# A change to a kernel

A Trainium2 kernel in raw Bass. Each change is traced through the code before it is run; then its result is given, and at the end why.

## The inputs

From the reference program:

~~~python
D_MODEL = 1024
BATCH = 1
SEQ = 256
DEPTH = 2
D_FF = 2816
NORM_EPS = 1e-6
HY_WIDTH = D_MODEL // 4
HY_ORDER = 2
HY_SHORT = 3
HY_BANDS = 16
HY_EMB = 1 + 2 * HY_BANDS
HY_FILTER_HIDDEN = 64
HY_FAST_DECAY_PCT = 0.3
HY_SLOW_DECAY_PCT = 1.5
HY_DECAY_TARGET = 1e-2
HY_DECAY_SHIFT = 0.0
HY_IN = (HY_ORDER + 1) * HY_WIDTH
MLA_HEADS = 4
MLA_QK_NOPE = 128
MLA_QK_ROPE = 64
MLA_V_HEAD = 128
MLA_Q_LORA = D_MODEL // 4
MLA_KV_LORA = D_MODEL // 8
MLA_WIDTH = MLA_HEADS * MLA_V_HEAD
ROPE_BASE = 10000.0
Q_BLOCK = 128
GLA_HEADS = 4
GLA_WIDTH = D_MODEL // 4
GLA_KEY = GLA_WIDTH // 2
GLA_DK = GLA_KEY // GLA_HEADS
GLA_DV = GLA_WIDTH // GLA_HEADS
GLA_GATE_RANK = 16
GLA_GATE_NORM = 16.0
GLA_CHUNK = 64
MIX_WIDTH = HY_WIDTH + MLA_WIDTH + GLA_WIDTH
IN_SPLITS = (HY_IN, MLA_Q_LORA, MLA_KV_LORA, MLA_QK_ROPE, GLA_KEY, GLA_KEY, GLA_WIDTH, GLA_GATE_RANK, GLA_GATE_RANK, GLA_WIDTH)
IN_WIDTH = sum(IN_SPLITS)
kernel_name = 'hybrid_hyena_mla_gla_macaron_encoder'
~~~

The reference program's inputs, by name, type and shape:

~~~text
x: float32 [1, 256, 1024]
ffn1_norm: float32 [2, 1024]
ffn1_w_gate: float32 [2, 1024, 2816]
ffn1_w_up: float32 [2, 1024, 2816]
ffn1_w_down: float32 [2, 2816, 1024]
mix_norm: float32 [2, 1024]
w_in: float32 [2, 1024, 2016]
hy_conv_w: float32 [2, 3, 768]
hy_conv_b: float32 [2, 768]
hy_filt_w1: float32 [2, 33, 64]
hy_filt_b1: float32 [2, 64]
hy_filt_freq1: float32 [2, 64]
hy_filt_w2: float32 [2, 64, 64]
hy_filt_b2: float32 [2, 64]
hy_filt_freq2: float32 [2, 64]
hy_filt_w3: float32 [2, 64, 1024]
hy_skip: float32 [2, 2, 256]
hy_out_norm: float32 [2, 256]
mla_q_norm: float32 [2, 256]
mla_w_uq: float32 [2, 256, 768]
mla_kv_norm: float32 [2, 128]
mla_w_ukv: float32 [2, 128, 1024]
mla_out_norm: float32 [2, 512]
gla_w_gate_fwd: float32 [2, 16, 128]
gla_b_gate_fwd: float32 [2, 128]
gla_w_gate_bwd: float32 [2, 16, 128]
gla_b_gate_bwd: float32 [2, 128]
gla_head_norm: float32 [2, 64]
w_out: float32 [2, 1024, 1024]
ffn2_norm: float32 [2, 1024]
ffn2_w_gate: float32 [2, 1024, 2816]
ffn2_w_up: float32 [2, 1024, 2816]
ffn2_w_down: float32 [2, 2816, 1024]
final_norm: float32 [1024]
~~~

## The kernel

This version passes the check below. Parts that the changes do not touch are left out, as marked.

~~~python
from contextlib import ExitStack
import math
import numpy as np
import concourse.bass as bass
from concourse import mybir
F32 = mybir.dt.float32
F32R = mybir.dt.float32r
U8 = mybir.dt.uint8
ACT = mybir.ActivationFunctionType
ALU = mybir.AluOpType
AX = mybir.AxisListType
P = 128
SEQ, D, FF, DEPTH = 256, 1024, 2816, 2
T = SEQ // P
KD = D // P
CH = FF // 256
RING = 3
SLOT = 4 * 512
FFN_SLOTS = 3 * CH
MIX = FFN_SLOTS
MIX_SLOTS = 15
FFN2 = MIX + MIX_SLOTS
SLOTS = FFN2 + FFN_SLOTS
S_G3, S_G2, S_G1, S_G4, S_UQN, S_UQR, S_UKV, S_WO = (MIX + n for n in (0, 2, 4, 6, 8, 9, 10, 11))
assert SLOTS % RING == 0 and CH % 2 == 1
HYW, HYE, HYF = 256, 33, 64
H, DN, DR, DV = 4, 128, 64, 128
GDK, GDV = 32, 64
LEVELS = 8
EPS = 1e-6
MLA_SCALE = float(DN + DR) ** -0.5
(C_G1, C_GM, C_G2, C_QN, C_KVN, C_GO, C_W0, C_W1, C_W2, C_CB, C_BG, C_FB1, C_FF1, C_FB2, C_FF2,
 NPAR) = np.cumsum([0, 8, 8, 8, 2, 1, 8, 6, 6, 6, 6, 2, 1, 1, 1, 1]).tolist()
I_D, I_CQ, I_M, I_H, I_G, I_EPS, I_POW, NCST = (128 + np.cumsum([0, 2, 4, 2, 2, 8, 8, 8])).tolist()
F_WIN, F_Z, F_W1, F_W2, F_W3, F_DFT, F_SKIP, NFIL = np.cumsum([0, 1024, 256, 64, 64, 1024, 768, 512]).tolist()
T_SS, T_R, T_S4, T_R4, T_SM, T_RM, T_SH, T_RH, T_S8, T_R8, T_MX, T_RS, T_RR, NST = np.cumsum(
    [0, 4, 2, 4, 4, 2, 2, 2, 2, 8, 8, 8, 8, 8]).tolist()
TWO_PI_A, TWO_PI_B = 6.28125, 2029.0 / 2 ** 20
TWO_PI_C = 2 * math.pi - TWO_PI_A - TWO_PI_B
ROUND = 1.5 * 2 ** 23
PI_F = 3.1415925
Y_TILES = [(0, 1), (2, 3), (4, 5), (6, 7)]
Y_BANKS = [5, 4, 5, 4]
TAP_BANKS = [5, 6, 4, 7]
NORMS = 3
TURNS = 4
LINKS = {"dve": 24, "pool": 49, "act": 2, "pool_start": 4}
class Mark:
    def __init__(self, sem, per):
        self.sem, self.per = sem, per
    def at(self, l, v=1):
        return l * self.per + v
def pos(n):
    return (n + 1) % RING
def build(nc, x_d, w_d, par_d, cst_d, fil_d, gate_d, dft_d, rope_d, mask_d, fin_d, out_d):
    with ExitStack() as ctx:
        def sb(name, shape, dt=F32):
            return ctx.enter_context(nc.sbuf_tensor(name, shape, dt))
        def mark(name, per):
            return Mark(ctx.enter_context(nc.semaphore(name)), per)
        raw = [sb(f"w_raw{i}", [P, 4, 512]) for i in range(RING)]
        WH = [sb(f"w_high{i}", [P, 4, 512], F32R) for i in range(RING)]
        WL = [sb(f"w_low{i}", [P, 4, 512], F32R) for i in range(RING)]
        x = sb("x", [P, T, D])
        xn = sb("x_normed", [P, T, D])
        XH = sb("xT_high", [P, KD, SEQ], F32R)
        XL = sb("xT_low", [P, KD, SEQ], F32R)
        sg = sb("silu_gate", [P, 2, SEQ])
        hid = sb("hidden", [P, 2, SEQ])
        HHB = [sb(f"hT_high{i}", [P, 2, SEQ], F32R) for i in range(2)]
        HLB = [sb(f"hT_low{i}", [P, 2, SEQ], F32R) for i in range(2)]
        HH, HL = HHB[0], HLB[0]
        diag = sb("diag_rstd", [P, T, P])
        KVH = sb("kvT_high", [P, SEQ], F32R)
        KVL = sb("kvT_low", [P, SEQ], F32R)
        par_next = sb("par_next", [P, DEPTH, NPAR])
        par = sb("par", [P, NPAR])
        cst = sb("constants", [P, NCST])
        ident = cst[:, 0:P]
        st = sb("statistics", [P, NST])
        dft = sb("dft", [P, T, 512])
        idft = sb("inverse_dft", [P, 4, SEQ])
        rope = sb("rope", [P, 2, T, DR])
        mask = sb("level_masks", [P, LEVELS - 1, P], U8)
        wg = sb("gate_weights", [P, 2, P])
        KA = sb("filter_re", [P, 2, 512])
        KI = sb("filter_im", [P, 2, 512])
        KB = sb("filter_nyquist", [P, 512])
        scratch = sb("mixer_scratch", [P, 16896])
        cols = [0]
        def view(*dims, at=None):
            n = int(np.prod(dims))
            a = cols[0] if at is None else at
            if at is None:
                cols[0] += n
            v = scratch[:, a:a + n]
            if len(dims) == 2:
                v = v.rearrange("p (a b) -> p a b", b=dims[1])
            if len(dims) == 3:
                v = v.rearrange("p (a b c) -> p a b c", b=dims[1], c=dims[2])
            return v
        QN, QR, KN = view(H, SEQ), view(H, SEQ), view(H, SEQ)
        VM = view(T, H * DV)
        PE_ = view(H, SEQ)
        PT = view(2, H, P)
        AD = view(H, T, P)
        AC = view(H, T, P)
        Y = view(4, SEQ)
        TT = view(4, SEQ)
        filter_cols = cols[0]
        KR = view(SEQ)
        QK = view(2, SEQ)
        G = view(4, SEQ)
        Z = scratch[:, cols[0]:cols[0] + 4 * SEQ].rearrange("p (a b c) -> p a b c", a=2, b=2)
        QKL = [view(2, SEQ), view(2, SEQ)]
        VG, RG = view(T, 256), view(T, 256)
        C = view(4, SEQ)
        NV = view(3, T, 256)
        KT = view(2, T, DR)
        assert cols[0] <= 16896, cols[0]
        fil = scratch[:, 0:NFIL]
        at = NFIL
        H1, H2 = view(SEQ, at=at), view(SEQ, at=at + SEQ)
        ARG, TURN = view(SEQ, at=at + 2 * SEQ), view(SEQ, at=at + 3 * SEQ)
        HW = view(2, T, 512, at=at + 4 * SEQ)
        HS = view(T, 512, at=at + 4 * SEQ + 2048)
        HD = view(T, 512, at=at + 4 * SEQ + 3072)
        assert at + 4 * SEQ + 4096 <= filter_cols
        PS = ctx.enter_context(nc.psum_tensor("psum", [P, 8, 512], F32))
        s_in0, s_in1, s_cst, s_par0, s_par1, s_in = (mark(n, 0) for n in (
            "x_first_half", "x_second_half", "identity_landed", "params_landed", "next_params_landed", "constants_landed"))
        landed = [mark(f"slot_landed{i}", SLOTS // RING * 16) for i in range(RING)]
        s_hi, s_lo, s_used = mark("slot_high", SLOTS), mark("slot_low", SLOTS), mark("slot_used", SLOTS)
        s_par, s_mask = mark("params_copied", 1), mark("masks_made", 0)
        s_fil1, s_fil = mark("filter_mlp_landed", 16), mark("filter_pack_landed", 64)
        s_x = mark("x_updated", 4 * NORMS)
        s_ss, s_rstd, s_dg = mark("squares_summed", 4 * NORMS), mark("rstd", 2 * NORMS), mark("rstd_diagonal", 2 * NORMS)
        s_sum = mark("bank_summed", 3 * NORMS)
        s_tr, s_xh, s_xl = (mark(n, 4 * TURNS) for n in ("turned", "turned_high", "turned_low"))
        s_silu, s_h, s_hh, s_hl = (mark(n, 4 * CH) for n in ("silu", "hidden_done", "hT_high_done", "hT_low_done"))
        s_gain, s_y, s_out = mark("final_gain", 0), mark("final_normed", 0), mark("out_landed", 0)
        f_mm, f_arg, f_sin = mark("filter_mm", 2), mark("sine_argument", 2), mark("sine", 2)
        f_w3, f_hw, f_hs = mark("filter_taps", 4), mark("taps_windowed", 4), mark("taps_summed", 1)
        k_mm, k_ev = mark("filter_dft", 5), mark("filter_dft_copied", 5)
        c_base, c_conv, c_tr, c_nat = mark("conv_centre", 6), mark("conv_done", 6), mark("conv_turned", 3), mark("conv_natural", 3)
        g_qk, g_in, g_z, g_az = mark("gla_qk", 1), mark("gate_in", 1), mark("gate_mm", 1), mark("gate_logits", 1)
        g_ln, g_g0 = mark("gate_log", 1), mark("gate_exponents", 1)
        g_e, g_lq, g_gu = mark("level_exp", LEVELS), mark("level_qk", LEVELS), mark("level_exponents", LEVELS - 1)
        g_ls, g_la = mark("level_scores", LEVELS + 1), mark("level_scores_kept", LEVELS + 1)
        g_vr = mark("gla_vr", 2)
        g_o, g_sq, g_s8, g_r8, g_y, g_r = (mark(n, 1) for n in ("gla_out", "gla_squares", "gla_sums", "gla_rstd", "gla_y", "gla_silu"))
        q_ss, q_r, q_n, q_kt, q_kr = (mark(n, 1) for n in ("latent_squares", "latent_rstd", "latent_normed", "k_rope_products", "k_rope"))
# ... lines 153 to 163 left out
        def linker(e, name):
            linked[name] = 0
            def link(l, ins):
                linked[name] += 1
                ins.then_inc(chain[name].sem, 1)
                e.wait_ge(chain[name].sem, chain[name].at(l, linked[name]))
            return link
        def hold(e, name):
            e.sem_inc(s_step[name].sem, 1)
        def used(l, n):
            return s_used.at(l, n + RING + 1)
        block = ctx.enter_context(nc.Block())
        @block.sync
        def _(e):
            def fetch(n, p):
                src = w_d[bass.ds(n, 1), :, :].rearrange("s p n -> (s p) n")
                e.dma_start(raw[p][:].rearrange("p a b -> p (a b)"), src).then_inc(landed[p].sem, 16)
            def stream(first, last):
                with e.Fori(first, last) as i:
                    for u in range(RING):
                        e.wait_ge(s_lo.sem, (i - 1) * RING + u + 1)
                        fetch(i * RING + u, pos(u))
            for t, m in ((0, s_in0), (1, s_in1)):
                e.dma_start(x[:, t, :], x_d[t * P:(t + 1) * P, :]).then_inc(m.sem, 16)
            for n in range(RING):
                fetch(n, pos(n))
            stream(1, FFN_SLOTS // RING // 2)
            for dst, src in ((dft[:].rearrange("p a b -> p (a b)"), dft_d[:, 0:1024]),
                             (idft[:].rearrange("p a b -> p (a b)"), dft_d[:, 1024:2048]),
# ... lines 193 to 195 left out
            e.wait_ge(s_lo.sem, DEPTH * SLOTS - RING + 1)
            e.dma_start(raw[pos(0)][:].rearrange("p a b -> p (a b)"), w_d[0]).then_inc(landed[pos(0)].sem, 16)
            e.wait_ge(s_x.sem, s_x.at(DEPTH - 1, 12))
            e.dma_start(C.rearrange("p a b -> p (a b)"), fin_d.rearrange("(a d) -> a d", a=1).to_broadcast([P, D])).then_inc(s_in.sem, 16)
# ... lines 200 to 206 left out
        def _(e):
# ... lines 208 to 210 left out
            def rstd(l, m, v, src, dst, inv, n, done):
                e.wait_ge(m.sem, m.at(l, v))
                a, b = st[:, src:src + n], st[:, dst:dst + n]
                link(l, e.tensor_tensor(b, a, cst[:, inv:inv + n], ALU.mult))
                link(l, e.tensor_tensor(b, b, cst[:, I_EPS:I_EPS + n], ALU.add))
                e.tensor_tensor(b, b, cst[:, I_POW:I_POW + n], ALU.pow).then_inc(done.sem, 1)
            def x_rstd(l, j, link=link):
                for t in range(T):
                    r = st[:, T_R + t:T_R + t + 1]
                    e.wait_ge(s_ss.sem, s_ss.at(l, 4 * j + 2 * t + 1))
                    link(l, e.tensor_tensor(r, st[:, T_SS + 2 * t:T_SS + 2 * t + 1], cst[:, I_D:I_D + 1], ALU.add))
                    e.wait_ge(s_ss.sem, s_ss.at(l, 4 * j + 2 * t + 2))
                    link(l, e.tensor_tensor(r, r, st[:, T_SS + 2 * t + 1:T_SS + 2 * t + 2], ALU.add))
                    e.tensor_tensor(r, r, cst[:, I_POW:I_POW + 1], ALU.pow).then_inc(s_rstd.sem, 1)
            def levels(l, b):
                B = 1 << b
# ... lines 227 to 229 left out
                sb_, pf, sf, pb_ = g
                def add(to, side, of, oside, i, last=False):
                    o = of[:, :, oside, i:i + 1].to_broadcast([P, n, B])
                    return e.tensor_tensor(to[:, :, side, :], to[:, :, side, :], o, ALU.add)
                link(l, add(sf, 0, pf, 1, B - 1))
                link(l, add(pb_, 1, sb_, 0, 0))
                link(l, add(pf, 1, pf, 0, B - 1))
                add(sb_, 0, sb_, 1, 0).then_inc(g_gu.sem, 1)
            x_rstd(0, 0, linker(e, "pool_start"))
            with e.Fori(0, DEPTH) as l:
                e.wait_ge(s_x.sem, s_x.at(l, 4))
                for rows_, a, b in ((HYF, F_Z, F_DFT), (P, F_WIN, F_Z), (P, F_DFT, F_SKIP), (1, F_SKIP, NFIL)):
                    src = fil_d[bass.ds(l, 1), 0:rows_, a:b].rearrange("s p n -> (s p) n")
                    e.dma_start(fil[0:rows_, a:b], src).then_inc((s_fil1 if a == F_Z else s_fil).sem, 16)
                e.dma_start(wg[64:96, :, :].rearrange("p a b -> p (a b)"), gate_d[bass.ds(l, 1), :, :].rearrange("s p n -> (s p) n")).then_inc(s_fil.sem, 16)
                x_rstd(l, 1)
                for o in range(2):
                    for p in range(T):
# ... lines 248 to 250 left out
                        link(l, e.tensor_tensor(HD[:, p, o * 256:(o + 1) * 256], a, b, ALU.subtract))
                e.tensor_tensor(HS[0:1, 0, :], HS[0:1, 0, :], fil[0:1, F_SKIP:F_SKIP + 512], ALU.add).then_inc(f_hs.sem, 1)
                rstd(l, q_ss, 1, T_S4, T_R4, I_CQ, 4, q_r)
                e.wait_ge(q_kt.sem, q_kt.at(l))
                e.tensor_tensor(xn[:, :, 640:704], KT[:, 0], KT[:, 1], ALU.add).then_inc(q_kr.sem, 1)
                e.wait_ge(h_pr.sem, h_pr.at(l, 1))
                e.tensor_tensor(Y, Y, TT, ALU.add).then_inc(h_y.sem, 1)
                e.wait_ge(a_qt.sem, a_qt.at(l))
                e.tensor_tensor(xn[:, :, 768:1024], TT[:, 0:2, :], TT[:, 2:4, :], ALU.add).then_inc(a_qr.sem, 1)
                levels(l, 0)
                e.wait_ge(h_pr.sem, h_pr.at(l, 2))
                e.tensor_tensor(Y, Y, TT, ALU.add).then_inc(h_y.sem, 1)
                levels(l, 1)
                levels(l, 2)
# ... lines 265 to 276 left out
        def _(e):
# ... lines 278 to 281 left out
            def hi(l, n, occ=None):
                p, k = (pos(n), n // RING + 1) if occ is None else occ
                e.wait_ge(landed[p].sem, l * landed[p].per + k * 16)
                e.wait_ge(s_used.sem, l * SLOTS + n + 1)
                e.activation(WH[p][:], raw[p][:], ACT.Copy).then_inc(s_hi.sem, 1)
            def squares(l, j):
                for t in range(T):
                    for n in range(2):
                        q, c = 2 * t + n, T_SS + 2 * t + n
                        e.wait_ge(s_x.sem, s_x.at(l, 4 * j + 1 + q))
                        e.activation(xn[:, t, n * 512:(n + 1) * 512], x[:, t, n * 512:(n + 1) * 512], ACT.Square,
                                     accum_out=st[:, c:c + 1]).then_inc(s_ss.sem, 1)
            def turned_high(l, j, g, bank, tiles, col):
                e.wait_ge(s_tr.sem, s_tr.at(l, 4 * j + g + 1))
                for n, k in enumerate(tiles):
                    r = e.activation(XH[:, k, :], PS[:, bank, n * SEQ:(n + 1) * SEQ], ACT.Copy, scale=par[:, col + k:col + k + 1])
                r.then_inc(s_xh.sem, 1)
            def norm(l, j, turn, col, slot):
                if j:
                    hi(l, slot)
                    squares(l, j)
                e.wait_ge(s_par.sem, s_par.at(l))
                for g in range(4):
                    turned_high(l, turn, g, g, (2 * g, 2 * g + 1), col)
                hi(l, slot + 1)
            def silu(l, q, f, pr, slot):
                e.wait_ge(s_used.sem, used(l, slot))
                e.activation(sg[:, f, :], PS[:, 4 + 2 * pr + f, 0:SEQ], ACT.Silu).then_inc(s_silu.sem, 1)
            def ht_high(l, q, f, pr):
                e.wait_ge(s_h.sem, s_h.at(l, 2 * q + f + 1))
                e.activation(HHB[pr][:, f, :], hid[:, f, :], ACT.Copy).then_inc(s_hh.sem, 1)
            def sine(l, n, dst):
                e.wait_ge(f_arg.sem, f_arg.at(l, n + 1))
                e.activation(dst[0:HYF], ARG[0:HYF], ACT.Sin).then_inc(f_sin.sem, 1)
            def ffn(l, f, base, j, turn, col):
                norm(l, j, turn, col, base)
                hi(l, base + 2); hi(l, base + 3)
                def chunk(c, pr):
                    q = f * CH + (c - 1)
                    for h in range(2):
                        silu(l, q, h, 1 - pr, base + h if c is first else base + 3 * c - 4 + h)
                        if c is not first:
                            hi(l, base + 3 * c - 1 + h, (pos(base + 2 + h), base // RING + c - 1 + (2 + h) // RING + 1))
                        ht_high(l, q, h, 1 - pr)
                    hi(l, base + 3 * c + 1, (pos(base + 1), base // RING + c + 1))
                first = 1
                chunk(first, 1)
                if f == 0:
                    sine(l, 0, H1)
                with e.Fori(0, (CH - 3) // 2) as i:
                    chunk(i * 2 + 2, 0)
                    chunk(i * 2 + 3, 1)
                chunk(CH - 1, (CH - 1) % 2)
                q, pr = f * CH + CH - 1, (CH - 1) % 2
                silu(l, q, 0, pr, base + FFN_SLOTS - 4)
                hi(l, base + FFN_SLOTS - 1)
                ht_high(l, q, 0, pr)
                silu(l, q, 1, pr, base + FFN_SLOTS - 3)
                ht_high(l, q, 1, pr)
                if f == 0:
                    sine(l, 1, H2)
            def copy(dst, src, m=None, **kw):
                r = e.activation(dst, src, ACT.Copy, **kw)
                if m is not None:
                    r.then_inc(m.sem, 1)
            def conv_centre(tile, bank, dst):
                e.activation(C[:, dst, :], PS[:, bank, 0:SEQ], ACT.Identity, scale=par[:, C_W1 + tile:C_W1 + tile + 1],
                             bias=par[:, C_CB + tile:C_CB + tile + 1]).then_inc(c_base.sem, 1)
            def natural(l, n, which, bank):
                e.wait_ge(c_tr.sem, c_tr.at(l, n))
                copy(NV[:, which].rearrange("p a b -> p (a b)"), PS[:, bank, :], c_nat)
            def level_exp(l, b):
                B = 1 << b
                if b == 0:
                    e.wait_ge(g_g0.sem, g_g0.at(l))
                else:
                    e.wait_ge(g_gu.sem, g_gu.at(l, b))
                    e.wait_ge(g_lq.sem, g_lq.at(l, b))
                for n in range(2):
                    first = G[:, 2 * n:2 * n + 1, 0:1]
                    src = bass.AP(first.tensor, first.offset, [first.ap[0], [2 * B, SEQ // (2 * B)], [SEQ + B, 2], [1, B]])
                    dst = sg[:, n, :].rearrange("p (a w b) -> p a w b", w=2, b=B)
                    r = e.activation(dst, src, ACT.Exp)
                r.then_inc(g_e.sem, 1)
            def probs(l, s):
                e.wait_ge(a_mx.sem, a_mx.at(l, s + 1))
                if s:
                    e.wait_ge(a_pt.sem, a_pt.at(l, s))
                for h in range(H):
                    c = T_MX + 4 * s + h
                    r = e.activation(PE_[:, h, :], PS[:, 4 + 2 * s + h // 2, (h % 2) * SEQ:(h % 2 + 1) * SEQ], ACT.Exp,
                                     scale=MLA_SCALE, bias=st[:, c:c + 1], accum_out=st[:, T_RS + 4 * s + h:T_RS + 4 * s + h + 1])
                r.then_inc(a_p.sem, 1)
            def probs_turned(l, s):
                e.wait_ge(a_pt.sem, a_pt.at(l, s + 1))
                if s:
                    e.wait_ge(a_o.sem, a_o.at(l, s))
                copy(PT.rearrange("p a h c -> p (a h c)"), PS[:, 4 + 2 * s:6 + 2 * s, :], a_pte)
# ... lines 380 to 383 left out
            with e.Fori(0, DEPTH) as l:
# ... lines 385 to 468 left out
                e.wait_ge(g_o.sem, g_o.at(l))
                e.activation(sg[:].rearrange("p a b -> p (a b)"), PS[:, 7, :], ACT.Square).then_inc(g_sq.sem, 1)
                e.activation(RG, RG, ACT.Silu).then_inc(g_r.sem, 1)
                hi(l, S_WO + 3)
                turned_high(l, 2, 3, Y_BANKS[3], Y_TILES[3], C_GO)
# ... lines 474 to 477 left out
        def _(e):
            link = linker(e, "dve")
            def lo(l, n, p=None):
                p = pos(n) if p is None else p
                e.wait_ge(s_hi.sem, s_hi.at(l, n + 1))
                e.tensor_tensor(WL[p][:], raw[p][:], WH[p][:].bitcast(F32), ALU.subtract).then_inc(s_lo.sem, 1)
            def turned_low(l, j, g, bank, tiles, col):
                e.wait_ge(s_xh.sem, s_xh.at(l, 4 * j + g + 1))
                for n, k in enumerate(tiles):
                    r = e.scalar_tensor_tensor(out=XL[:, k, :], in0=PS[:, bank, n * SEQ:(n + 1) * SEQ], scalar=par[:, col + k:col + k + 1],
                                               in1=XH[:, k, :].bitcast(F32), op0=ALU.mult, op1=ALU.subtract)
                r.then_inc(s_xl.sem, 1)
            def diagonal(l, j, t):
                e.wait_ge(s_rstd.sem, s_rstd.at(l, 2 * j + t + 1))
                e.tensor_scalar(diag[:, t, :], ident, st[:, T_R + t:T_R + t + 1], float(D) ** 0.5, ALU.mult, ALU.mult).then_inc(s_dg.sem, 1)
            def norm_low(l, turn, col):
                for g in range(4):
                    turned_low(l, turn, g, g, (2 * g, 2 * g + 1), col)
            def gate(l, q, f, pr):
                e.wait_ge(s_silu.sem, s_silu.at(l, 2 * q + f + 1))
                e.tensor_tensor(hid[:, f, :], sg[:, f, :], PS[:, 4 + 2 * pr + f, SEQ:2 * SEQ], ALU.mult).then_inc(s_h.sem, 1)
            def ht_low(l, q, f, pr):
                e.wait_ge(s_hh.sem, s_hh.at(l, 2 * q + f + 1))
                e.tensor_tensor(HLB[pr][:, f, :], hid[:, f, :], HHB[pr][:, f, :].bitcast(F32), ALU.subtract).then_inc(s_hl.sem, 1)
            def update(l, slot, scale, j):
                for t in range(T):
                    for n in range(2):
                        if t * n:
                            if j != 0:
                                diagonal(l, j + 1, 0)
                            e.wait_ge(s_used.sem, used(l, slot))
                        else:
                            e.wait_ge(s_sum.sem, s_sum.at(l, 3 * j + 2 * t + n + 1))
                        xs = x[:, t, n * 512:(n + 1) * 512]
                        e.scalar_tensor_tensor(out=xs, in0=PS[:, t * 2 + n, :], scalar=scale, in1=xs, op0=ALU.mult, op1=ALU.add).then_inc(s_x.sem, 1)
                if j != 0:
                    diagonal(l, j + 1, 1)
            def argument(l, n, bank, b, f):
                e.wait_ge(f_mm.sem, f_mm.at(l, n + 1))
                a, t = ARG[0:HYF], TURN[0:HYF]
                link(l, e.tensor_scalar(a, PS[0:HYF, bank, 0:SEQ], par[0:HYF, b:b + 1], par[0:HYF, f:f + 1], ALU.add, ALU.mult))
                link(l, e.tensor_scalar(t, a, 1 / (2 * math.pi), ROUND, ALU.mult, ALU.add))
                link(l, e.tensor_scalar(t, t, -ROUND, None, ALU.add))
                for c in (TWO_PI_A, TWO_PI_B, TWO_PI_C):
                    link(l, e.scalar_tensor_tensor(out=a, in0=t, scalar=-c, in1=a, op0=ALU.mult, op1=ALU.add))
                e.tensor_scalar(a, a, PI_F, -PI_F, ALU.min, ALU.max).then_inc(f_arg.sem, 1)
            def ffn(l, f, base, j, turn, col):
                norm_low(l, turn, col)
                lo(l, base + 1)
                lo(l, base + 2); lo(l, base + 3)
                def chunk(c, pr):
                    q = f * CH + (c - 1)
                    for h in range(2):
                        gate(l, q, h, 1 - pr)
                        if c is not first:
                            lo(l, base + 3 * c - 1 + h, pos(base + 2 + h))
                        ht_low(l, q, h, 1 - pr)
                    lo(l, base + 3 * c + 1, pos(base + 1))
                first = 1
                if f == 0:
                    argument(l, 0, 7, C_FB1, C_FF1)
                chunk(first, 1)
                with e.Fori(0, (CH - 3) // 2) as i:
                    chunk(i * 2 + 2, 0)
                    chunk(i * 2 + 3, 1)
                chunk(CH - 1, (CH - 1) % 2)
                q, pr = f * CH + CH - 1, (CH - 1) % 2
                gate(l, q, 0, pr)
                lo(l, base + FFN_SLOTS - 1)
                ht_low(l, q, 0, pr)
                gate(l, q, 1, pr)
                ht_low(l, q, 1, pr)
                if f == 0:
                    argument(l, 1, 7, C_FB2, C_FF2)
                    lo(l, S_G3)
                else:
                    lo(l, SLOTS)
                update(l, base + FFN_SLOTS - 1, 0.5, 2 * f)
            def taps(l, n, tile, bank, dst):
                e.wait_ge(c_base.sem, c_base.at(l, n))
                link(l, e.scalar_tensor_tensor(out=C[:, dst, 1:SEQ], in0=PS[:, bank, 0:SEQ - 1], scalar=par[:, C_W0 + tile:C_W0 + tile + 1],
                                               in1=C[:, dst, 1:SEQ], op0=ALU.mult, op1=ALU.add))
                e.scalar_tensor_tensor(out=C[:, dst, 0:SEQ - 1], in0=PS[:, bank, 1:SEQ], scalar=par[:, C_W2 + tile:C_W2 + tile + 1],
                                       in1=C[:, dst, 0:SEQ - 1], op0=ALU.mult, op1=ALU.add).then_inc(c_conv.sem, 1)
            def level_qk(l, b):
                e.wait_ge(g_e.sem, g_e.at(l, b + 1))
                if b >= 2:
                    e.wait_ge(g_ls.sem, g_ls.at(l, b))
                e.tensor_tensor(QKL[b % 2], QK, sg[:], ALU.mult).then_inc(g_lq.sem, 1)
            def level_keep(l, b, bank=0):
                e.wait_ge(g_ls.sem, g_ls.at(l, b + 2))
                if b == 0:
                    e.wait_ge(g_la.sem, g_la.at(l, 1))
                hold(e, "dve")
                m = mask[:, b, :]
                m = bass.AP(m.tensor, m.offset, [m.ap[0], [0, H], [0, T], [1, P]])
                e.copy_predicated(AD, m, PS[:, bank:bank + 4, 0:256].rearrange("p h (t c) -> p h t c", t=T)).then_inc(g_la.sem, 1)
            def score_max(l, s):
                e.wait_ge(a_s.sem, a_s.at(l, s + 1))
                c = T_MX + 4 * s
                link(l, e.tensor_reduce(st[:, c:c + 4], PS[:, 4 + 2 * s:6 + 2 * s, :].rearrange("p b (h k) -> p (b h) k", h=2), AX.X, ALU.max))
                e.tensor_scalar(st[:, c:c + 4], st[:, c:c + 4], -MLA_SCALE, None, ALU.mult).then_inc(a_mx.sem, 1)
            def attended(l, s):
                e.wait_ge(a_o.sem, a_o.at(l, s + 1))
                a, b = T_RS + 4 * s, T_RR + 4 * s
                link(l, e.reciprocal(st[:, b:b + 4], st[:, a:a + 4]))
                r = st[:, b:b + 4]
                r = bass.AP(r.tensor, r.offset, [r.ap[0], [1, H], [0, DV]])
                e.tensor_tensor(xn[:, s, 256:768].rearrange("p (h d) -> p h d", h=H), PS[:, 4 + 2 * s, :].rearrange("p (h d) -> p h d", h=H),
                                r, ALU.mult).then_inc(a_oe.sem, 1)
            def products(l, o, b):
                e.wait_ge(h_u.sem, h_u.at(l, o + 1))
                if o:
                    e.wait_ge(h_inv.sem, h_inv.at(l, o))
                c = slice(o * 256, (o + 1) * 256)
                ur = PS[:, b, :].rearrange("p (m n) -> p m n", m=2)
                ui = PS[:, b + 1, :].rearrange("p (m n) -> p m n", m=2)
                e.tensor_tensor(Y[:, 0:2, :], ur, KA[:, :, c], ALU.mult)
                e.scalar_tensor_tensor(out=TT[:, 0:2, :], in0=ui, scalar=-1.0, in1=KI[:, :, c], op0=ALU.mult, op1=ALU.mult)
                e.tensor_tensor(Y[:, 2, :], ui[:, 0, :], KB[:, c], ALU.mult)
                e.tensor_tensor(Y[:, 3, :], ui[:, 1, :], KA[:, 1, c], ALU.mult)
                e.tensor_tensor(TT[:, 2:4, :], ur, KI[:, :, c], ALU.mult).then_inc(h_pr.sem, 1)
            def gated(l, o, b):
                e.wait_ge(h_inv.sem, h_inv.at(l, o + 1))
                dst = NV[:, 0] if o == 0 else xn[:, :, 0:256]
                e.tensor_tensor(dst, PS[:, b, :].rearrange("p (t n) -> p t n", t=T), NV[:, 1 + o], ALU.mult).then_inc(h_z.sem, 1)
            e.wait_ge(s_in0.sem, 16)
            e.sem_inc(s_x.sem, 2)
# ... lines 606 to 611 left out
            with e.Fori(0, DEPTH) as l:
# ... lines 613 to 616 left out
                def window(o, p):
                    e.wait_ge(f_w3.sem, f_w3.at(l, o * 2 + p + 1))
                    e.tensor_tensor(HW[:, o, p, :], PS[:, TAP_BANKS[o * 2 + p], :], fil[:, F_WIN + p * 512:F_WIN + (p + 1) * 512],
                                    ALU.mult).then_inc(f_hw.sem, 1)
# ... lines 621 to 659 left out
                e.scalar_tensor_tensor(out=G[:, 1, :], in0=Z[:, 1, 0, :], scalar=-1 / 16, in1=Z[:, 0, 0, :], op0=ALU.mult, op1=ALU.add)
                e.scalar_tensor_tensor(out=G[:, 0, :], in0=Z[:, 1, 1, :], scalar=-1 / 16, in1=Z[:, 0, 1, :], op0=ALU.mult, op1=ALU.add).then_inc(g_g0.sem, 1)
                lo(l, S_G4 + 1)
                for n in range(4):
# ... lines 664 to 671 left out
                def rp(n, a, b):
                    r = rope[:, n, :, a:b]
                    return bass.AP(r.tensor, r.offset, [r.ap[0], [DR, T], [0, H], [1, b - a]])
# ... lines 675 to 706 left out
                level_keep(l, 5)
                lo(l, S_WO + 2)
                attended(l, 1)
                level_qk(l, 7)
# ... lines 711 to 718 left out
                e.wait_ge(g_sq.sem, g_sq.at(l))
                e.tensor_reduce(st[:, T_S8:T_S8 + 8], sg[:].rearrange("p t (h d) -> p (t h) d", d=GDV), AX.X, ALU.add).then_inc(g_s8.sem, 1)
                e.wait_ge(g_r8.sem, g_r8.at(l))
                r8 = st[:, T_R8:T_R8 + 8]
                r8 = bass.AP(r8.tensor, r8.offset, [r8.ap[0], [1, 8], [0, GDV]])
                og = hid[:].rearrange("p t (h d) -> p (t h) d", d=GDV)
                link(l, e.tensor_tensor(og, PS[:, 7, :].rearrange("p (n d) -> p n d", d=GDV), r8, ALU.mult))
                e.wait_ge(g_r.sem, g_r.at(l))
                e.tensor_tensor(xn[:, :, 768:1024], hid[:], RG, ALU.mult).then_inc(g_y.sem, 1)
                lo(l, S_WO + 3)
                turned_low(l, 2, 3, Y_BANKS[3], Y_TILES[3], C_GO)
                lo(l, FFN2)
                update(l, S_WO + 3, 1.0, 1)
                ffn(l, 1, FFN2, 2, 3, C_G2)
# ... lines 733 to 736 left out
            for t in range(T):
                for n in range(2):
                    c = slice(n * 512, (n + 1) * 512)
                    e.scalar_tensor_tensor(out=xn[:, t, c], in0=x[:, t, c], scalar=st[:, T_R + t:T_R + t + 1], in1=gain[:, c],
                                           op0=ALU.mult, op1=ALU.mult).then_inc(s_y.sem, 1)
        @block.tensor
        def _(e):
            e.sem_inc(s_used.sem, RING)
            def passes(out, ah, al, bh, bl, start, stop):
                e.matmul(out, ah, bh, start=start, stop=False)
                e.matmul(out, ah, bl, start=False, stop=False)
                return e.matmul(out, al, bh, start=False, stop=stop)
            def turn_group(l, j, g, bank, tiles):
                for n, k in enumerate(tiles):
                    for t in range(T):
                        r = e.transpose(PS[:, bank, n * SEQ + t * P:n * SEQ + (t + 1) * P], xn[:, t, k * P:(k + 1) * P], ident)
                r.then_inc(s_tr.sem, 1)
            def norm(l, j, turn):
                for t in range(T):
                    e.wait_ge(s_dg.sem, s_dg.at(l, 2 * j + t + 1))
                    for k in range(KD):
                        if t == 0 and k == 6:
                            e.wait_ge(s_x.sem, s_x.at(l, 4 * j + 4))
                        r = e.matmul(PS[:, k // 2, (k % 2) * SEQ + t * P:(k % 2) * SEQ + (t + 1) * P], x[:, t, k * P:(k + 1) * P], diag[:, t, :],
                                     start=True, stop=True)
                        if t == 1 and k % 2:
                            r.then_inc(s_tr.sem, 1)
            def x_tile(l, turn, k, first):
                if first and k % 2 == 0:
                    e.wait_ge(s_xl.sem, s_xl.at(l, 4 * turn + k // 2 + 1))
            def rows(l, turn, n, half, width, banks, inc=None):
                p = pos(n)
                e.wait_ge(s_lo.sem, s_lo.at(l, n + 1))
                for t in range(T):
                    for kk in range(4):
                        k = half * 4 + kk
                        x_tile(l, turn, k, t == 0)
                        r = passes(PS[:, banks[t], 0:width], XH[:, k, t * P:(t + 1) * P], XL[:, k, t * P:(t + 1) * P],
                                   WH[p][:, kk, 0:width], WL[p][:, kk, 0:width], k == 0, k == KD - 1)
                    if inc is not None and t == 0:
                        r.then_inc(inc.sem, 1)
                return r
            def columns(l, turn, n, half, tiles):
                p = pos(n)
                e.wait_ge(s_lo.sem, s_lo.at(l, n + 1))
                for kk in range(4):
                    k = half * 4 + kk
                    x_tile(l, turn, k, True)
                    for c, b in tiles:
                        r = passes(PS[:, b, 0:SEQ], WH[p][:, kk, c:c + P], WL[p][:, kk, c:c + P], XH[:, k, :], XL[:, k, :], k == 0, k == KD - 1)
                return r
            def down(l, n, p, q, pr, first, last, f):
                e.wait_ge(s_lo.sem, s_lo.at(l, n + 1))
                order = [(h, t) for t in range(T) for h in range(2)] if last else [(h, t) for h in range(2) for t in range(T)]
                for h, t in order:
                    if t == 0:
                        e.wait_ge(s_hl.sem, s_hl.at(l, 2 * q + h + 1))
                    for m in range(2):
                        r = passes(PS[:, t * 2 + m, :], HHB[pr][:, h, t * P:(t + 1) * P], HLB[pr][:, h, t * P:(t + 1) * P],
                                   WH[p][:, h * 2 + m, :], WL[p][:, h * 2 + m, :], first and h == 0, last and h == 1)
                        if last and h == 1 and t * m == 0:
                            r.then_inc(s_sum.sem, 1)
                r.then_inc(s_used.sem, 1)
            def gate_up(l, turn, n, p, half, pr, first):
                e.wait_ge(s_lo.sem, s_lo.at(l, n + 1))
                for g in range(2):
                    for k in range(KD):
                        if first:
                            x_tile(l, turn, k, g == 0)
                        a = slice((k % 2) * 256 + g * P, (k % 2) * 256 + (g + 1) * P)
                        r = passes(PS[:, 4 + 2 * pr + half, g * SEQ:(g + 1) * SEQ], WH[p][:, k // 2, a], WL[p][:, k // 2, a],
                                   XH[:, k, :], XL[:, k, :], k == 0, k == KD - 1)
                r.then_inc(s_used.sem, 1)
            def filter_mm(l, n, w, src, rows_, bank):
                if n == 0:
                    e.wait_ge(s_fil1.sem, s_fil1.at(l, 16))
                else:
                    e.wait_ge(f_sin.sem, f_sin.at(l, n))
                hold(e, "pe")
                e.matmul(PS[0:HYF, bank, 0:SEQ], fil[0:rows_, w:w + HYF], src[0:rows_], start=True, stop=True).then_inc(f_mm.sem, 1)
            def taps_mm(l, o):
                for p in range(T):
                    e.matmul(PS[:, TAP_BANKS[o * 2 + p], :], H2[0:HYF, p * P:(p + 1) * P], fil[0:HYF, F_W3 + o * 512:F_W3 + (o + 1) * 512],
                             start=True, stop=True).then_inc(f_w3.sem, 1)
            def ffn(l, f, base, j, turn):
                norm(l, j, turn)
                gate_up(l, turn, base, pos(base), 0, 0, True)
                gate_up(l, turn, base + 1, pos(base + 1), 1, 0, True)
                def chunk(c, pr, first=False):
                    q = f * CH + (c - 1)
                    gate_up(l, turn, base + 3 * c - 1, pos(base + 2), 0, pr, False)
                    if f == 0 and first:
                        e.wait_ge(f_arg.sem, f_arg.at(l, 1))
                    gate_up(l, turn, base + 3 * c, pos(base), 1, pr, False)
                    if f == 0 and c is last:
                        filter_mm(l, 1, F_W2, H1, HYF, 7)
                    down(l, base + 3 * c + 1, pos(base + 1), q, 1 - pr, first, False, f)
                last = CH - 1
                if f == 0:
                    filter_mm(l, 0, F_W1, fil[:, F_Z:F_Z + SEQ], HYE, 7)
                chunk(1, 1, True)
                with e.Fori(0, (CH - 3) // 2) as i:
                    chunk(i * 2 + 2, 0)
                    chunk(i * 2 + 3, 1)
                chunk(last, last % 2)
                down(l, base + FFN_SLOTS - 1, pos(base + FFN_SLOTS - 1), f * CH + last, last % 2, False, True, f)
            def level_scores(l, b, bank=0):
                if b >= 0:
                    e.wait_ge(g_lq.sem, g_lq.at(l, b + 1))
                    e.wait_ge(g_la.sem, g_la.at(l, b + 1))
                qk = QK if b < 0 else QKL[b % 2]
                for t in range(T):
                    o = t if b < LEVELS - 1 else 1 - t
                    for h in range(H):
                        r = e.matmul(PS[:, bank + h, t * P:(t + 1) * P], qk[32 * h:32 * h + 32, 1, t * P:(t + 1) * P],
                                     qk[32 * h:32 * h + 32, 0, o * P:(o + 1) * P], start=True, stop=True)
                r.then_inc(g_ls.sem, 1)
            def hy_dft(l, o, b):
                for part in range(2):
                    for m in range(2):
                        for p in range(T):
                            r = e.matmul(PS[:, b + part, m * 256:(m + 1) * 256], dft[:, p, part * 256 + m * P:part * 256 + (m + 1) * P],
                                         NV[:, 0, p, :], start=(p == 0), stop=(p == T - 1))
                r.then_inc(h_u.sem, 1)
            def hy_inverse(l, o, b, halves=range(T)):
                e.wait_ge(h_y.sem, h_y.at(l, o + 1))
                for t in halves:
                    for m in range(4):
                        r = e.matmul(PS[:, b, t * 256:(t + 1) * 256], idft[:, m, t * P:(t + 1) * P], Y[:, m, :], start=(m == 0), stop=(m == 3))
                return r
            def scores(l, s, heads=range(H)):
                for h in heads:
                    out = PS[:, 4 + 2 * s + h // 2, (h % 2) * SEQ:(h % 2 + 1) * SEQ]
                    e.matmul(out, QN[:, h, s * P:(s + 1) * P], KN[:, h, :], start=True, stop=False)
                    r = e.matmul(out, QR[0:DR, h, s * P:(s + 1) * P], KR[0:DR, :], start=False, stop=True)
                return r
            def turn_probs(l, s):
                e.wait_ge(a_p.sem, a_p.at(l, s + 1))
                for k in range(T):
                    for h in range(H):
                        r = e.transpose(PS[:, 4 + 2 * s + k, h * P:(h + 1) * P], PE_[:, h, k * P:(k + 1) * P], ident)
                r.then_inc(a_pt.sem, 1)
            def attend(l, s):
                e.wait_ge(a_pte.sem, a_pte.at(l, s + 1))
                for h in range(H):
                    for k in range(T):
                        r = e.matmul(PS[:, 4 + 2 * s, h * P:(h + 1) * P], PT[:, k, h, :], VM[:, k, h * P:(h + 1) * P], start=(k == 0), stop=(k == T - 1))
                r.then_inc(a_o.sem, 1)
            def turn_conv(l, dst, bank):
                for t in range(T):
                    for j in range(2):
                        r = e.transpose(PS[:, bank, t * 256 + j * P:t * 256 + (j + 1) * P], C[:, dst + j, t * P:(t + 1) * P], ident)
                r.then_inc(c_tr.sem, 1)
            def project(l, g, t, i):
                p, k = pos(S_WO + g), Y_TILES[g][i]
                for m in range(2):
                    r = passes(PS[:, t * 2 + m, :], XH[:, k, t * P:(t + 1) * P], XL[:, k, t * P:(t + 1) * P],
                               WH[p][:, 2 * i + m, :], WL[p][:, 2 * i + m, :], g == 0 and i == 0, g == 3 and i == 1)
                    if g == 3 and i == 1 and t * m == 0:
                        r.then_inc(s_sum.sem, 1)
                return r
# ... lines 898 to 971 left out
                def keys(heads):
                    for h in heads:
                        r = passes(PS[:, (4, 1)[h // 2], (h % 2) * SEQ:(h % 2 + 1) * SEQ], WH[p][:, 0, h * P:(h + 1) * P],
                                   WL[p][:, 0, h * P:(h + 1) * P], KVH[:], KVL[:], True, True)
                    return r
# ... lines 977 to 1049 left out
N_IN = 3
def ffn_slots(gate, up, down):
    out, last = [], None
    for c in range(CH):
        at = slice(c * 256, (c + 1) * 256)
        for half in range(2):
            r = slice(at.start + half * P, at.start + (half + 1) * P)
            a = np.stack([gate[:, r].reshape(KD, P, P), up[:, r].reshape(KD, P, P)], 2)
            out.append(a.transpose(1, 0, 2, 3).reshape(P, SLOT))
        if last is not None:
            out.append(last)
        last = down[at].reshape(2, P, D).transpose(1, 0, 2).reshape(P, SLOT)
    return out + [last]
def mix_slots(w_in, w_uq, w_ukv, w_out):
    def two(cols):
        w = np.zeros((D, 512), np.float32)
        at = 0
        for a, b in cols:
            w[:, at:at + b - a] = w_in[:, a:b]
            at += b - a
        w = w.reshape(2, 4, P, 512).transpose(0, 2, 1, 3)
        return [w[0].reshape(P, SLOT), w[1].reshape(P, SLOT)]
    def one(parts):
        w = np.zeros((P, 4, 512), np.float32)
        for n, a in enumerate(parts):
            w[:, n, :a.shape[1]] = a
        return [w.reshape(P, SLOT)]
# ... lines 1077 to 1130 left out
def kernel(**inputs):
# ... lines 1132 to 1138 left out
    fil, gates = np.zeros((DEPTH, P, NFIL), f32), np.zeros((DEPTH, 32, 2 * P), f32)
# ... lines 1140 to 1143 left out
        def tiles(v):
            return v.reshape(-1, P).T
# ... lines 1146 to 1173 left out
    args = [nc.dram_tensor(n, v.shape, _mybir.dt.from_np(v.dtype), kind="ExternalInput").ap() for n, v in arrays.items()]
    args.append(nc.dram_tensor("out_0_dram", (SEQ, D), F32, kind="ExternalOutput").ap())
# ... lines 1176 to 1179 left out
~~~

## The check

Each version is built for the chip and then run in the instruction-level simulator with its race detector on. The run must end, and the outputs must be finite and agree with the reference within bounds. A version can fail by a data race, a semaphore race, a deadlock, NaN or inf, wrong values, a read of memory that it has not written, or a refusal by the build. The simulator fills memory that was never written with NaN and refuses most reads of bytes that still belong to an earlier tile. The race detector takes semaphore waits and drains, with what follows from them, as order. Queue order serves between TensorE's matmuls and transposes, except in the row-tile case below; on another engine it does not order a compute instruction's write after an earlier compute instruction's read, whatever the distance. It also counts as data races, when nothing orders them, two engines on one PSUM bank and 32-partition quadrant, reads included; two matmuls from different row tiles of one tiling mode into one bank and quadrant; and two Pool instructions in which different Q7 cores both read or both write the same 16 partitions, the cores being counted from each operand's start partition. A wait on an engine's compute instruction covers its earlier compute instructions. Most reads of SBUF or PSUM bytes last written under another tensor's name are refused, padding included.

## Change 1, to the kernel above

~~~diff
--- before.py
+++ after.py
@@ -63,8 +63,8 @@
         WL = [sb(f"w_low{i}", [P, 4, 512], F32R) for i in range(RING)]
         x = sb("x", [P, T, D])
         xn = sb("x_normed", [P, T, D])
-        XH = sb("xT_high", [P, KD, SEQ], F32R)
-        XL = sb("xT_low", [P, KD, SEQ], F32R)
+        XB = sb("xT_split", [P, KD, 2, SEQ], F32R)
+        XH, XL = XB[:, :, 0, :], XB[:, :, 1, :]
         sg = sb("silu_gate", [P, 2, SEQ])
         hid = sb("hidden", [P, 2, SEQ])
         HHB = [sb(f"hT_high{i}", [P, 2, SEQ], F32R) for i in range(2)]
@@ -118,6 +118,7 @@
         NV = view(3, T, 256)
         KT = view(2, T, DR)
         assert cols[0] <= 16896, cols[0]
+        part, both = C[:, 0:2, :], C[:, 2:4, :]
         fil = scratch[:, 0:NFIL]
         at = NFIL
         H1, H2 = view(SEQ, at=at), view(SEQ, at=at + SEQ)
@@ -137,6 +138,7 @@
         s_ss, s_rstd, s_dg = mark("squares_summed", 4 * NORMS), mark("rstd", 2 * NORMS), mark("rstd_diagonal", 2 * NORMS)
         s_sum = mark("bank_summed", 3 * NORMS)
         s_tr, s_xh, s_xl = (mark(n, 4 * TURNS) for n in ("turned", "turned_high", "turned_low"))
+        s_part, s_both = mark("part_copied", 4 * CH), mark("parts_added", 4 * CH)
         s_silu, s_h, s_hh, s_hl = (mark(n, 4 * CH) for n in ("silu", "hidden_done", "hT_high_done", "hT_low_done"))
         s_gain, s_y, s_out = mark("final_gain", 0), mark("final_normed", 0), mark("out_landed", 0)
         f_mm, f_arg, f_sin = mark("filter_mm", 2), mark("sine_argument", 2), mark("sine", 2)
@@ -304,9 +306,12 @@
                 for g in range(4):
                     turned_high(l, turn, g, g, (2 * g, 2 * g + 1), col)
                 hi(l, slot + 1)
-            def silu(l, q, f, pr, slot):
+            def part_copy(l, q, f, slot):
                 e.wait_ge(s_used.sem, used(l, slot))
-                e.activation(sg[:, f, :], PS[:, 4 + 2 * pr + f, 0:SEQ], ACT.Silu).then_inc(s_silu.sem, 1)
+                e.activation(part, PS[:, 4 + 2 * f:6 + 2 * f, SEQ:2 * SEQ], ACT.Copy).then_inc(s_part.sem, 1)
+            def silu(l, q, f):
+                e.wait_ge(s_both.sem, s_both.at(l, 2 * q + f + 1))
+                e.activation(sg[:, f, :], both[:, 0, :], ACT.Silu).then_inc(s_silu.sem, 1)
             def ht_high(l, q, f, pr):
                 e.wait_ge(s_h.sem, s_h.at(l, 2 * q + f + 1))
                 e.activation(HHB[pr][:, f, :], hid[:, f, :], ACT.Copy).then_inc(s_hh.sem, 1)
@@ -319,9 +324,10 @@
                 def chunk(c, pr):
                     q = f * CH + (c - 1)
                     for h in range(2):
-                        silu(l, q, h, 1 - pr, base + h if c is first else base + 3 * c - 4 + h)
+                        part_copy(l, q, h, base + h if c is first else base + 3 * c - 4 + h)
                         if c is not first:
                             hi(l, base + 3 * c - 1 + h, (pos(base + 2 + h), base // RING + c - 1 + (2 + h) // RING + 1))
+                        silu(l, q, h)
                         ht_high(l, q, h, 1 - pr)
                     hi(l, base + 3 * c + 1, (pos(base + 1), base // RING + c + 1))
                 first = 1
@@ -333,10 +339,12 @@
                     chunk(i * 2 + 3, 1)
                 chunk(CH - 1, (CH - 1) % 2)
                 q, pr = f * CH + CH - 1, (CH - 1) % 2
-                silu(l, q, 0, pr, base + FFN_SLOTS - 4)
+                part_copy(l, q, 0, base + FFN_SLOTS - 4)
                 hi(l, base + FFN_SLOTS - 1)
+                silu(l, q, 0)
                 ht_high(l, q, 0, pr)
-                silu(l, q, 1, pr, base + FFN_SLOTS - 3)
+                part_copy(l, q, 1, base + FFN_SLOTS - 3)
+                silu(l, q, 1)
                 ht_high(l, q, 1, pr)
                 if f == 0:
                     sine(l, 1, H2)
@@ -495,7 +503,10 @@
                     turned_low(l, turn, g, g, (2 * g, 2 * g + 1), col)
             def gate(l, q, f, pr):
                 e.wait_ge(s_silu.sem, s_silu.at(l, 2 * q + f + 1))
-                e.tensor_tensor(hid[:, f, :], sg[:, f, :], PS[:, 4 + 2 * pr + f, SEQ:2 * SEQ], ALU.mult).then_inc(s_h.sem, 1)
+                e.tensor_tensor(hid[:, f, :], sg[:, f, :], both[:, 1, :], ALU.mult).then_inc(s_h.sem, 1)
+            def add_parts(l, q, f):
+                e.wait_ge(s_part.sem, s_part.at(l, 2 * q + f + 1))
+                e.tensor_tensor(both, PS[:, 4 + 2 * f:6 + 2 * f, 0:SEQ], part, ALU.add).then_inc(s_both.sem, 1)
             def ht_low(l, q, f, pr):
                 e.wait_ge(s_hh.sem, s_hh.at(l, 2 * q + f + 1))
                 e.tensor_tensor(HLB[pr][:, f, :], hid[:, f, :], HHB[pr][:, f, :].bitcast(F32), ALU.subtract).then_inc(s_hl.sem, 1)
@@ -528,27 +539,30 @@
                 def chunk(c, pr):
                     q = f * CH + (c - 1)
                     for h in range(2):
-                        gate(l, q, h, 1 - pr)
+                        add_parts(l, q, h)
                         if c is not first:
                             lo(l, base + 3 * c - 1 + h, pos(base + 2 + h))
+                        gate(l, q, h, 1 - pr)
                         ht_low(l, q, h, 1 - pr)
                     lo(l, base + 3 * c + 1, pos(base + 1))
                 first = 1
                 if f == 0:
-                    argument(l, 0, 7, C_FB1, C_FF1)
+                    argument(l, 0, 3, C_FB1, C_FF1)
                 chunk(first, 1)
                 with e.Fori(0, (CH - 3) // 2) as i:
                     chunk(i * 2 + 2, 0)
                     chunk(i * 2 + 3, 1)
                 chunk(CH - 1, (CH - 1) % 2)
                 q, pr = f * CH + CH - 1, (CH - 1) % 2
+                add_parts(l, q, 0)
+                lo(l, base + FFN_SLOTS - 1)
                 gate(l, q, 0, pr)
-                lo(l, base + FFN_SLOTS - 1)
                 ht_low(l, q, 0, pr)
+                add_parts(l, q, 1)
                 gate(l, q, 1, pr)
                 ht_low(l, q, 1, pr)
                 if f == 0:
-                    argument(l, 1, 7, C_FB2, C_FF2)
+                    argument(l, 1, 4, C_FB2, C_FF2)
                     lo(l, S_G3)
                 else:
                     lo(l, SLOTS)
@@ -746,6 +760,9 @@
                 e.matmul(out, ah, bh, start=start, stop=False)
                 e.matmul(out, ah, bl, start=False, stop=False)
                 return e.matmul(out, al, bh, start=False, stop=stop)
+            def split_passes(out, half, ah, al, k):
+                e.matmul(out, ah, XB[:, k, :, :], start=k == 0, stop=False)
+                return e.matmul(out[:, 0:SEQ], al, XH[:, k, :], start=False, stop=k == KD - 1)
             def turn_group(l, j, g, bank, tiles):
                 for n, k in enumerate(tiles):
                     for t in range(T):
@@ -804,8 +821,7 @@
                         if first:
                             x_tile(l, turn, k, g == 0)
                         a = slice((k % 2) * 256 + g * P, (k % 2) * 256 + (g + 1) * P)
-                        r = passes(PS[:, 4 + 2 * pr + half, g * SEQ:(g + 1) * SEQ], WH[p][:, k // 2, a], WL[p][:, k // 2, a],
-                                   XH[:, k, :], XL[:, k, :], k == 0, k == KD - 1)
+                        r = split_passes(PS[:, 4 + 2 * half + g, :], half, WH[p][:, k // 2, a], WL[p][:, k // 2, a], k)
                 r.then_inc(s_used.sem, 1)
             def filter_mm(l, n, w, src, rows_, bank):
                 if n == 0:
@@ -824,16 +840,19 @@
                 gate_up(l, turn, base + 1, pos(base + 1), 1, 0, True)
                 def chunk(c, pr, first=False):
                     q = f * CH + (c - 1)
+                    e.wait_ge(s_both.sem, s_both.at(l, 2 * q + 1))
                     gate_up(l, turn, base + 3 * c - 1, pos(base + 2), 0, pr, False)
+                    e.wait_ge(s_both.sem, s_both.at(l, 2 * q + 2))
+                    gate_up(l, turn, base + 3 * c, pos(base), 1, pr, False)
+                    if f == 0 and c is last:
+                        e.wait_ge(s_both.sem, s_both.at(l, 2 * q + 3))
+                        filter_mm(l, 1, F_W2, H1, HYF, 4)
                     if f == 0 and first:
                         e.wait_ge(f_arg.sem, f_arg.at(l, 1))
-                    gate_up(l, turn, base + 3 * c, pos(base), 1, pr, False)
-                    if f == 0 and c is last:
-                        filter_mm(l, 1, F_W2, H1, HYF, 7)
                     down(l, base + 3 * c + 1, pos(base + 1), q, 1 - pr, first, False, f)
                 last = CH - 1
                 if f == 0:
-                    filter_mm(l, 0, F_W1, fil[:, F_Z:F_Z + SEQ], HYE, 7)
+                    filter_mm(l, 0, F_W1, fil[:, F_Z:F_Z + SEQ], HYE, 3)
                 chunk(1, 1, True)
                 with e.Fori(0, (CH - 3) // 2) as i:
                     chunk(i * 2 + 2, 0)
~~~

### Trace

1. The hunks in order.
   - XH and XL become halves of one tensor XB [P, KD, 2, SEQ].
   - part = C[:, 0:2, :] and both = C[:, 2:4, :] are named over mixer scratch C.
   - Semaphores s_part and s_both are added, 4*CH = 44 per layer.
   - ACT: silu splits into part_copy (PSUM banks 4+2f and 5+2f, columns 256:512, into part) and silu (both[:, 0] into sg). Chunk and tail are reordered.
   - DVE: gate reads both[:, 1]; add_parts is new; argument reads bank 3, then bank 4, in place of 7.
   - PE: split_passes is added. gate_up writes banks 4+2*half+g. Waits on s_both are added. filter_mm moves to banks 3 and 4, and the f_arg wait moves to before down.

2. XB layout. `XB[:, k, :, :]` is 2*256 = 512 contiguous fp32 words per partition, the moving limit, and the output `PS[:, 4+2*half+g, :]` is one whole 2 KiB bank. Columns 0:256 hold WH·XH and columns 256:512 hold WH·XL; the third product, WL·XH, adds onto columns 0:256. With k == 0 starting the group, the bank's written bits clear once, and the later matmul on columns 0:256 accumulates where the first set bits. The sum of both halves is the old three-pass result. XH and XL bytes are still written by turned_high and turned_low before x_tile's waits release the matmuls. Size is unchanged.

3. Operands. part_copy is ACT PSUM to SBUF over 2x256. add_parts has one PSUM input and one SBUF input, both starting at partition 0. The result is both[:, 0] = gate and both[:, 1] = up, since g indexes the bank. Legal and numerically right.

4. Does reuse of banks collide with readers? For c = 1, q = 0: PE waits s_both ≥ 1 before rewriting banks 4 and 5. add_parts(0, 0) waited on s_part 1, so both ACT's and DVE's reads are over. It waits s_both ≥ 2 before banks 6 and 7. In middle chunk c = 5, q = 4, the waits are 9 and 10, matching add_parts(4, 0) and (4, 1). For c = 10, q = 9, they are 19 and 20. The bank side closes.

5. filter_mm. The first one writes bank 3 after x_tile has waited for the fourth s_xl group, hence after both readers of bank 3. down, which writes bank 3, waits f_arg 1, incremented after argument's read. The second waits s_both ≥ 2*9+3 = 21, which is add_parts(10, 0), the last reader of banks 4 and 5. Can that wait hang? add_parts(10, 0) needs part_copy(10, 0), which needs slot base+29 used, and PE issued that gate_up earlier in chunk 10. The intervening `hi(base+31)` needs slot base+28 used, which is chunk 9's down. No cycle. argument(l, 1, 4, ...) reads bank 4 before update; norm(l, 1, ...) on PE needs a diagonal resting on updated x, so the next layer part follows that read.

6. part, both, sg within a layer. part_copy(q, 1) overwrites part after ACT's silu(q, 0) waited on s_both, so add_parts(q, 0) has read it. add_parts(q, 1) overwrites both after ht_low(q, 0) waited on s_hh. That follows ht_high, which waited on s_h from gate(q, 0), and gate had waited on s_silu. So ACT's read and DVE's own read are both covered. silu(q, f) overwrites sg[f] after s_both of an add_parts behind the previous gate. These are closed by waits.

7. Who else touches C? C lies above filter_cols, so fil, H1, H2, ARG and HW do not overlap it. In the mixer it holds the convolution; the FFN at f = 1 comes after that. Sync also has a writer, unchanged by the diff: `e.dma_start(C.rearrange("p a b -> p (a b)"), fin_d...)`. It writes all 4*256 = 1024 columns, therefore both part and both. Is it issued after the last FFN is over?

8. Its second gate is `e.wait_ge(s_x.sem, s_x.at(DEPTH - 1, 12))`, value 1*12 + 12 = 24. squares(l, 0) and `s_x.at(l, 4)` at a layer's start show that the initial load brings s_x to 4. Each update adds 4: layer 0 ends at 16. In layer 1, FFN1's update reaches 20, `update(l, S_WO + 3, 1.0, 1)` reaches 24, and FFN2's update reaches 28. So 24 is met before `ffn(l, 1, FFN2, 2, 3, C_G2)` starts. This wait does not cover that FFN.

9. The wait before it on sync may delay issue: `s_lo ≥ DEPTH * SLOTS - RING + 1`. SLOTS = 33 + 15 + 33 = 81, so the value is 162 - 2 = 160. Layer 1's slot n gives 81 + n + 1, so 160 is n = 78. With base = FFN2 = 48, n = base + 30 = base + 3c - 1 + h at c = 10, h = 1. The DVE order there is add_parts(q, 1), lo(78), gate, ht_low. So the DMA may be issued once lo(78) completes. This narrows step 8: the early chunks are over, but the end of the FFN is not.

10. What remains after lo(78), with q = 11 + 9 = 20 then 21? gate(20, 1) still reads both[:, 1]. After it come part_copy(21, 0) writing part, add_parts(21, 0) reading part and writing both, silu(21, 0), gate(21, 0), and the same for h = 1. Sync waits for none of them, and none of these instructions waits for the DMA before touching C. Within the printed waits, sync's raw DMA signals landed[pos(0)], which fetches w_d[0] and is needed by `lo(l, SLOTS)` later; it is not the C transfer, whose completion goes to s_in. The DMA write is thus unordered with ACT writes and reads, and with DVE writes and reads, of the same bytes.

11. Could a left-out line order them? The FFN code is fully printed on ACT and DVE and holds no wait on s_in. Sync's two waits and the DMA stand in consecutive printed lines, with only the raw DMA between the waits. Nothing between can add order. For DMA, the Trainium skill's page "DMA: Bandwidth & Descriptors" states that the ordering available is the completion semaphore. If the DMA lands first, part_copy would also overwrite gain columns and damage the final scale, but the unordered pair is met earlier.

12. Forecast: the deciding point is the final gain's DMA into C, released at s_lo = 160 and s_x = 24, against the last layer's tail uses of part and both. It holds on every schedule, because no wait joins the two. Wrong values or contaminated gain would be the consequence, ranked below it. Bank reuse, the filter move and the new semaphores closed. A data race is expected.

Verdict before the run: it fails with a data race (chance of passing: 4 in 100).

### Result

The version failed with a data race.

~~~text
RaceCondition: Single-core race (core 0)
WRITE(mixer_scratch) without proper synchronization with prior op READ(mixer_scratch) which is Activation instruction #660, but this WRITE is only synchronized with Activation instructions through #659. The current op is SDMA packets on HWDGE queue of SP (qSPDynamicHW) engines 0,1,2,3,4,5,6,7,8,9,10,11,12,13,14,15 (#168 on engine 0).
Prior Instruction I-1386 : ACT Activation wait:S[parts_added]>=R[Activation_tmp_1383] out=[dt.float32@silu_gate_set+256:[[512, 128], [1, 256]]] in=[dt.float32@mixer_scratch_set+14592:[[16896, 128], [1, 256]], 0, 1, 0] func=ActivationFunctionType.Silu  update:S[silu]++1
Current Instruction I-145 :  SP DMACopy wait:S[x_updated]>=24 out=[dt.float32@mixer_scratch_set+14080:[[16896, 128], [1, 1024]]] in=[dt.float32@in_fin_dram_set:[[0, 128], [1, 1024]]] queue=qSPDynamicHW mode=Copy oob_is_err=True cce_op=AluOpType.bypass single_packet=False ant_dge_precooked=True  update:S[constants_landed]+=16
~~~

## Trying a fix

Step 10 found this overlap. SP's `S[x_updated]>=24` precedes the last FFN; Activation #660, `silu(20, 1)`, reads `both` at 14592 inside the 1024 columns from 14080. `s_lo` 160 orders only through #659, `hi(78)`. The DMA needs the last `gate`: `s_h` 88.

~~~diff
--- before.py
+++ after.py
@@ -198,5 +198,5 @@
             e.wait_ge(s_lo.sem, DEPTH * SLOTS - RING + 1)
             e.dma_start(raw[pos(0)][:].rearrange("p a b -> p (a b)"), w_d[0]).then_inc(landed[pos(0)].sem, 16)
-            e.wait_ge(s_x.sem, s_x.at(DEPTH - 1, 12))
+            e.wait_ge(s_h.sem, s_h.at(DEPTH - 1, 4 * CH))
             e.dma_start(C.rearrange("p a b -> p (a b)"), fin_d.rearrange("(a d) -> a d", a=1).to_broadcast([P, D])).then_inc(s_in.sem, 16)
             for t in range(T):
~~~

Each layer makes 44 `s_h` increments, so 88 is the last gate. It waited for the last `silu`, which waited for the last `add_parts` and, through it, `part_copy`; the `s_x` 24 update is earlier on the same engine. No FFN instruction waits for the gain, and slot 0's refetch is issued before it, so no cycle appears. The remaining risk is a left-out final line or a numerical fault hidden by the early stop; both seem small. Chance of passing: 91 in 100.

The patched version passed the check.

The run confirms that waiting for `s_h` 88 closes the overlap, and it reached the end with right values; the patched version was not run on a chip. The patch cures the fault and keeps the whole change. It gives up only the gain load's overlap with the tail of the last FFN. The passed check covers the bank, filter and reorder hunks together; no run tested any of them alone.

## Why change 1 failed

A transfer into shared scratch must be ordered after the earlier phase's last use of those bytes. Before the change the FFN did not use C, so a wait met ahead of the last FFN sufficed. A chip is exposed too: the Trainium skill's page "DMA: Bandwidth & Descriptors" gives the completion semaphore as what orders later work after a DMA, and no FFN instruction waits on it. What can hold the DMA back is a wait on SP before its issue, and SP's two waits do not cover the tail. An early gain could enter the Silu input, or be overwritten.

The trace in hindsight. The forecast was right. Steps 7 to 10 decided it: the DMA covers all of C, `s_x` 24 is met before the last FFN, and `s_lo` 160 is lo(78) at c = 10, h = 1.

Step 10 is incomplete: its list of what remains starts with gate(20, 1) and omits silu(20, 1), the read that the message names. ACT is covered only through the `hi` ahead of it. Step 11's damage to the gain assumes that `gain` is C, whose definition is left out.

The first result settles that the two sync waits do not protect C. It does not settle the bank and filter moves of steps 4 and 5 by itself; the patched version, which keeps them, passed the check.

To carry over. When a change borrows a scratch buffer for a new phase, list every other reader and writer of those bytes, including late DMAs, and compute from the wait values whether each is ordered before or after every new use that it conflicts with.
